# A change to a kernel

A Trainium2 kernel in Tile for eight cores. Each change is traced through the code before it is run; then its result is given, and at the end why.

## The inputs

From the reference program:

~~~python
D_MODEL = 2048
BATCH = 1
SEQ = 256
DEPTH = 1
GRID_W = 64
CTX_LEN = 256
N_HEADS_ATTN = 16
HEAD_DIM = 64
D_ATTN = N_HEADS_ATTN * HEAD_DIM
D_MIX = D_MODEL
D_CONV = D_MIX - D_ATTN
N_CONV_GROUPS = 16
CONV_WIDTH = 3
WIN_H = 8
WIN_W = 16
ROW_BLOCK = 2
D_FF = 5632
ROPE_BASE = 10000.0
EPS = 1e-6
N_MOD = 9
SPLITS = (D_ATTN, 2 * D_ATTN, 3 * D_ATTN, 3 * D_ATTN + D_CONV, 3 * D_ATTN + 2 * D_CONV)
D_IN = 3 * D_ATTN + 3 * D_CONV
kernel_name = "hybrid_na_shortconv_macaron_dit_layer"
_drawn_inputs = setup_float32
def setup_float32(seed: int = 0) -> dict:
    key = jax.random.key(0)
    ks = jax.random.split(key, 24)
    f32 = jnp.float32
    L, D = DEPTH, D_MODEL
    def nrm(k, shape, s):
        return jax.random.normal(k, shape, f32) * s
    def gain(k, shape):
        return 1.0 + 0.05 * jax.random.normal(k, shape, f32)
    return {
        "x": nrm(ks[0], (BATCH, SEQ, D), 1.0),
        "c": nrm(ks[1], (BATCH, D), 1.0),
        "ctx": nrm(ks[2], (BATCH, CTX_LEN, D), 1.0),
        "c_ctx": nrm(ks[3], (D,), 1.0),
        "w_ada": nrm(ks[4], (L, D, N_MOD * D), 0.5 * D ** -0.5),
        "b_ada": nrm(ks[5], (L, N_MOD * D), 0.02),
        "ff1_norm": gain(ks[6], (L, D)),
        "ff1_w_in": nrm(ks[7], (L, D, 2 * D_FF), D ** -0.5),
        "ff1_w_out": nrm(ks[8], (L, D_FF, D), D_FF ** -0.5),
        "mix_norm": gain(ks[9], (L, D)),
        "w_in": nrm(ks[10], (L, D, D_IN), D ** -0.5),
        "q_norm": gain(ks[11], (L, HEAD_DIM)),
        "k_norm": gain(ks[12], (L, HEAD_DIM)),
        "rpb": nrm(ks[13], (L, N_HEADS_ATTN, 2 * WIN_H - 1, 2 * WIN_W - 1), 0.1),
        "conv_w": nrm(ks[14], (L, CONV_WIDTH, D_CONV), CONV_WIDTH ** -0.5),
        "conv_b": nrm(ks[15], (L, D_CONV), 0.02),
        "out_norm_attn": gain(ks[16], (L, D_ATTN)),
        "out_norm_conv": gain(ks[17], (L, D_CONV)),
        "w_out": nrm(ks[18], (L, D_MIX, D), D_MIX ** -0.5),
        "ff2_norm": gain(ks[19], (L, D)),
        "ff2_w_in": nrm(ks[20], (L, D, 2 * D_FF), D ** -0.5),
        "ff2_w_out": nrm(ks[21], (L, D_FF, D), D_FF ** -0.5),
    }
def setup_float32(seed=0):
    import zlib
    import numpy as np
    out = dict(_drawn_inputs(seed))
    spreads = {}
    factors = {'ff1_norm': 7.116,
     'mix_norm': 2.911,
     'q_norm': 8.0,
     'k_norm': 8.0,
     'rpb': 40.716,
     'conv_b': 64.0,
     'out_norm_attn': 25.79,
     'out_norm_conv': 25.75,
     'ff2_norm': 8.0}
    for name, (base, spread) in spreads.items():
        noise = np.random.default_rng([zlib.crc32(name.encode()), seed]).standard_normal(out[name].shape)
        drawn = base * np.exp(spread * noise) if base else spread * noise
        out[name] = __import__('jax').numpy.asarray(drawn.astype(out[name].dtype))
    for name, factor in factors.items():
        out[name] = (out[name] * factor).astype(out[name].dtype)
    return out
def setup_inputs():
    return {k: jnp.asarray(v).astype(jnp.bfloat16) for k, v in setup_float32(0).items()}
~~~

## The kernel

This version passes the check below. Parts that the changes do not touch are left out, as marked.

~~~python
import numpy as np
import ml_dtypes
import concourse.bass as bass
import concourse.tile as tile
from concourse import mybir
BF = mybir.dt.bfloat16
F32 = mybir.dt.float32
F16 = mybir.dt.float16
HS = 2.0 ** -6
ALU = mybir.AluOpType
ACT = mybir.ActivationFunctionType
AX = mybir.AxisListType
GROUPS = [list(range(8))]
# ... lines 14 to 28 left out
def _tables():
# ... lines 30 to 38 left out
    kc = np.arange(64)
# ... lines 40 to 49 left out
def kernel(tc, ins, outs):
# ... lines 51 to 64 left out
    ):
        def T(shape, dt=F32, name=None, tag=None, pool=ap, **kw):
            return pool.tile(shape, dt, name=name, tag=tag or name, **kw)
        nbank = [0]
        rot = list(range(8))
        def PS(shape, dt=F32, bank=None):
            b = rot[nbank[0] % len(rot)] if bank is None else bank
            nbank[0] += bank is None
            return pp.tile(shape, dt, name=f"bank{b}", tag=f"bank{b}")
# ... lines 74 to 102 left out
        def load_ada(j, after=None):
# ... lines 104 to 109 left out
        for cc in range(2):
# ... lines 111 to 115 left out
        eyf = T([128, 128], F32, "eyf", pool=cp)
# ... lines 117 to 119 left out
        def load_ffin(v, nm, ks, ts, after=None):
# ... lines 121 to 129 left out
        ones = T([128, 128], BF, "ones", pool=cp)
# ... lines 131 to 180 left out
        pt = T([128, 32], F32, "pt", pool=cp)
# ... lines 182 to 184 left out
        def ada_mm(j, bank=None):
# ... lines 186 to 190 left out
        def bias2(j, b=None):
            src = (pt[:, 12:30] if b is None else b[:]).rearrange("p (c j) -> p j c", c=2)[:, j]
            return src.unsqueeze(2).to_broadcast([128, 2, 2])
        def ada_scale(j, grow, dst, mul=1.0, bank=None):
            ps = ada_mm(j, bank)
            t = T([128, 2, 2], F32, f"adat{j}")
            nc.vector.tensor_tensor(t[:], ps[:], bias2(j, pb1), ALU.add)
            g = pt[:, grow:grow + 2].unsqueeze(2).to_broadcast([128, 2, 2])
            if mul != 1.0:
                nc.vector.scalar_tensor_tensor(dst, t[:], float(mul), g, ALU.mult, ALU.mult)
            else:
                nc.vector.tensor_tensor(dst, t[:], g, ALU.mult)
        def ada_shift(j, dst, bank=None):
            ps = ada_mm(j, bank)
            nc.vector.tensor_tensor(dst, ps[:], bias2(j), ALU.add)
        def ada_gate(j, dst, mul):
            ps = ada_mm(j)
            nc.vector.tensor_tensor(dst, ps[:], bias2(j), ALU.add)
            if mul != 1.0:
                nc.vector.tensor_scalar(dst, dst, mul, None, ALU.mult)
        def ag(out, in_, pat, stream=None, extra=()):
            pairs = [(out, in_, pat)] + list(extra)
            with tc.collective(replica_groups=GROUPS, shared_outs=[o for o, _, _ in pairs], sems=1, stream=stream) as cc:
                (recv,) = cc.sems
                n = 0
                for o, i, p in pairs:
                    n += cc.remote_dma_broadcast_einops(o, i, remote_sem=recv, repeat=p, sizes={"a": 4, "p": 16} if "(a p)" in p else None)
                cc.wait_inc(recv, n, acquire=[o for o, _, _ in pairs])
        def ag2(out, in_, out2, in2, mid=None):
            with tc.collective(replica_groups=GROUPS, shared_outs=[out, out2], sems=2) as cc:
                r0, r1 = cc.sems
                n0 = cc.remote_dma_broadcast_einops(out, in_, remote_sem=r0, repeat="R p f -> S p R f")
                if mid:
                    mid()
                n1 = cc.remote_dma_broadcast_einops(out2, in2, remote_sem=r1, repeat="R p f -> S p R f")
                cc.wait_inc(r0, n0, acquire=[out])
                cc.wait_inc(r1, n1, acquire=[out2])
        def a2a(out, in_, stream=None):
            with tc.collective(replica_groups=GROUPS, shared_outs=[out], sems=1, stream=stream) as cc:
                (recv,) = cc.sems
                n = cc.remote_dma_broadcast_einops(out, in_, remote_sem=recv, rearrange="R p S f -> S p R f")
                cc.wait_inc(recv, n, acquire=[out])
        def keep_warm(n):
            ps = PS([128, 512], F32)
# ... lines 235 to 238 left out
        ada_scale(1, 0, m1s[:, :, 0:2])
        norm_b(xnT, 1, xt[1])
        ada_shift(0, m1s[:, :, 2:4])
        keep_warm(5)
        ag(m1[:].rearrange("p r h c -> p r (h c)"), m1s[:].rearrange("p h c -> p (h c)"), "R p f -> S p R f")
        rope = T([128, 2, 256], F16, "rope", pool=cp)
        nc.gpsimd.dma_start(out=rope[:].rearrange("p a b -> p (a b)"), in_=ropet[:, :])
        qkg = T([128, 2], BF, "qkg", pool=cp)
        for j, nm in enumerate(("q_norm", "k_norm")):
            for hh in range(2):
                nc.gpsimd.dma_start(out=qkg[hh * 64:(hh + 1) * 64, j:j + 1], in_=ins[nm][0].rearrange("(p o) -> p o", o=1))
        bias = T([128, 2, 2, 256], BF, "bias", pool=cp)
        rp = ins["rpb"]
        for qt in range(2):
            for h in range(2):
                for a in range(2):
                    off = h * 465 + (7 - (2 * qt + 1 - a)) * 31 + 15 - 63
                    src = bass.AP(rp[:].tensor, off, [[1, 64], [31, 4], [1, 64]])
                    nc.gpsimd.dma_start(out=bias[a * 64:(a + 1) * 64, qt, h, :].rearrange("p (r c) -> p r c", r=4), in_=src)
        def modulate_k(dst, src, mods, k, v):
            g, b = mods[:, k // 2, k % 2, v:v + 1], mods[:, k // 2, k % 2, 2 + v:3 + v]
            if k % 2:
                return nc.scalar.activation(dst, src, ACT.Identity, bias=b, scale=g)
            return nc.vector.tensor_scalar(dst, src, g, b, ALU.mult, ALU.add)
# ... lines 263 to 266 left out
        hidx = T([128, 6, 256], F16, "hidx")
        hidc = T([128, 6, 256], F16, "hidc")
# ... lines 269 to 274 left out
        def swiglu(dst, s, lo, hi):
            nc.vector.scalar_tensor_tensor(dst[0:64], lo, HS, s[0:64], ALU.mult, ALU.mult)
            if hi is not None:
                nc.vector.scalar_tensor_tensor(dst[64:128], hi, HS, s[64:128], ALU.mult, ALU.mult)
        nbank[0] = 0
        banks = [PS([128, 512], F32) for _ in range(6)]
        rot[:] = [6, 7]
# ... lines 282 to 286 left out
        ct = [T([128, 2048], BF, f"ct{i}", tag=f"rcv{i}") for i in range(2)]
# ... lines 288 to 292 left out
        csd = T([128, 2, 256], BF, "csd")
        nc.sync.dma_start(out=xs[:], in_=ins["x"][0].rearrange("(t p) c -> p t c", p=128)[:, :, bass.ds(pid * 256, 256)])
        nc.sync.dma_start(out=csd[:], in_=ins["ctx"][0].rearrange("(t p) c -> p t c", p=128)[:, :, bass.ds(pid * 256, 256)])
# ... lines 296 to 326 left out
        rot[:] = [6, 7, 5, 0, 1, 2, 3, 4]
# ... lines 328 to 335 left out
        class FFIn:
            def __init__(self, w, h, n, nm):
                self.w, self.h, self.n, self.nm = w, h, n, nm
                ps = PS([128, n], F32)
# ... lines 340 to 343 left out
            def pair(self, i, dst, dst5):
                n = self.n
                ps = PS([128, 2, n], F32)
# ... lines 347 to 358 left out
        for i in range(5):
            ffc.pair(i, hidc[:, i, :], hidc[:, 5, :])
            if i == 0:
                ada_gate(2, gate1[:], 0.5 / HS)
            elif i == 1:
                ada_scale(4, 2, g2[:], HS)
            elif i == 2:
                ada_shift(3, s2[:])
        w2 = []
        load_ffin(w2v, "w2_", range(6), w2)
        class FF2In:
            def __init__(self, w, h, n, nm):
                self.w, self.h, self.n, self.nm = w, h, n, nm
                ps = PS([128, n + 1], F32)
# ... lines 373 to 375 left out
            def begin(self, rb):
                n, self.rb, ps = self.n, rb, self.ps0
                bi = T([128, 1], F32, f"ffb5{self.nm}")
                nc.scalar.copy(bi[:], ps[:, n:n + 1])
                t = T([128, n], F32, f"fft5{self.nm}", tag="cgs")
# ... lines 381 to 383 left out
                nc.scalar.activation(self.s5[0:64], t[0:64], ACT.Silu, bias=bi[0:64], scale=1.0)
            def pair(self, i):
                n = self.n
                ps = PS([128, 2, n + 1], F32)
# ... lines 388 to 391 left out
            def finish(self, i, ps, dst, dst5):
                n = self.n
                bi = T([128, 2], F32, f"ffb{i % 3}")
                nc.scalar.copy(bi[:], ps[:, :, n])
                t = T([128, 2, n], F32, f"fft{i % 3}", tag=("ta0", "tb0", "tc0")[i % 3])
                nc.vector.tensor_tensor(t[:], ps[:, :, 0:n], self.rb.unsqueeze(1).to_broadcast([128, 2, n]), ALU.mult)
                s = T([128, n], F32, f"sil{i % 3}h", tag=f"sil{i % 2}")
                nc.scalar.activation(s[:], t[:, 0, :], ACT.Silu, bias=bi[:, 0:1], scale=1.0)
                nc.vector.scalar_tensor_tensor(dst[0:64], self.prev[0], self.prev[1], s[0:64], ALU.add, ALU.mult)
                nc.vector.scalar_tensor_tensor(dst[64:128], t[0:64, 1, :], bi[0:64, 1:2], s[64:128], ALU.add, ALU.mult)
                self.prev = (t[64:128, 1, :], bi[64:128, 1:2])
                if i == 4:
                    nc.vector.scalar_tensor_tensor(dst5[0:64], self.prev[0], self.prev[1], self.s5[0:64], ALU.add, ALU.mult)
        def shard_T(src, nm):
            o = T([128, 2, 256], F32, nm)
            ps = PS([128, 2, 256], BF)
            for h in range(2):
                for t in range(2):
                    nc.tensor.transpose(ps[:, h, t * 128:(t + 1) * 128], src[:, t, h * 128:(h + 1) * 128], ident)
            nc.vector.tensor_copy(o[:], ps[:])
            return o
        qg = T([128, 2], F32, "qg")
        nc.vector.tensor_copy(qg[:, 0:1], qkg[:, 0:1])
        nc.vector.tensor_scalar(qg[:, 1:2], qkg[:, 1:2], 8.0, None, ALU.mult)
        zp = T([128, 258], F16, "zp", tag="zp")
        nc.vector.memset(zp[:], 0.0)
        eps = {}
        for nm, v in (("d", HS * HS * EPS), ("h", 64 * EPS), ("o", EPS)):
            eps[nm] = T([128, 1], F32, f"eps{nm}")
# ... lines 421 to 426 stand in the diff
        cTs = shard_T(csd, "cTs")
        tap2 = T([128, 2, 128], BF, "tap2", tag="xs")
        tap = [tap2[:, 0, :], tap2[:, 1, :], T([128, 128], BF, "tap")[:]]
        for i in range(3):
            nc.vector.tensor_scalar(tap[i], ident, pt[:, 8 + i:9 + i], None, ALU.mult)
        def ff1_out_part(hid, half, snd, Ss):
            for S in Ss:
                d = S * 2 + half
                ps = PS([128, 256], F32)
                for k in range(6):
                    nc.tensor.matmul(ps[:], lhsT=w1o[k // 2][:, k % 2, d * 128:(d + 1) * 128], rhs=hid[:, k, :], start=(k == 0), stop=(k == 5))
                i = (nc.vector.tensor_copy if S % 2 else nc.scalar.copy)(snd[:, S, :], ps[:])
            return i
        def resid(dst, rcv, base, gate, fill=()):
            fill = list(fill) + [lambda: None] * 3
            nc.vector.tensor_tensor(rcv[:, 0:4, :], rcv[:, 0:4, :], rcv[:, 4:8, :], ALU.add)
            fill[0]()
            nc.vector.tensor_tensor(rcv[:, 0:2, :], rcv[:, 0:2, :], rcv[:, 2:4, :], ALU.add)
            fill[1]()
            nc.vector.tensor_tensor(rcv[:, 0, :], rcv[:, 0, :], rcv[:, 1, :], ALU.add)
            nc.vector.scalar_tensor_tensor(dst, rcv[:, 0, :], gate, base, ALU.mult, ALU.add)
        def stats_col(dst, srcs, n, bank=None, copy=None):
            m = n // 128
            ps = PS([128, m], F32, bank)
            for t in range(m):
                for i, q in enumerate(srcs):
                    nc.tensor.matmul(ps[:, t:t + 1], lhsT=q[:, t * 128:(t + 1) * 128], rhs=ones[:, 0:1], start=(i == 0), stop=(i == len(srcs) - 1))
            return (copy or nc.vector.tensor_copy)(dst, ps[:])
        def rstd_cols(r8, m, nm):
            r = T([128, m], F32, f"rc{nm}")
            nc.vector.tensor_reduce(r[:], r8.rearrange("p r m -> p m r"), AX.X, ALU.add)
            rsqrt(r[:], r[:], HS * HS / D, HS * HS * EPS, [128, m], f"c{nm}")
            return r
        def diags(r, m, first=0):
            dg = [T([128, 128], F32, f"dg{first + j}") for j in range(m)]
            for j in range(m):
                nc.vector.tensor_scalar(dg[j][:], eyf[:], r[:, j:j + 1], None, ALU.mult)
            return dg
        def bcast_diags(dst, dg, bank=None):
            ps = PS([128, len(dg), 128], F32, bank)
            for j, d in enumerate(dg):
                nc.tensor.matmul(ps[:, j, :], lhsT=onesf[:], rhs=d[:], start=True, stop=True)
            nc.scalar.copy(dst, ps[:])
        def bcast_cols(dst, r, m, nm):
            bcast_diags(dst, diags(r, m))
        FT = {"x": "xnT", "f0": "tok0", "f1": "tok1"}
        class Share:
            def __init__(self, n, nm):
                self.n, self.nm, self.m = n, nm, n // 128
                self.xb = T([128, 2, n + 2], F16, f"xb{nm}")
                self.sq = T([128, 2, n], BF, f"sq{nm}", tag="hsqq" if nm == "f1" else "sq")
                if nm == "c":
                    self.hf = [T([128, 8, n + 2], F16, f"full{nm}{h}", tag=("cnTa", "cnTb")[h]) for h in range(2)]
                    self.h = lambda k: self.hf[k % 2][:, k // 2, :]
                else:
                    self.full = T([128, 8, 2, n + 2], F16, f"full{nm}", tag=FT[nm])
                    self.h = lambda k: self.full[:, k // 2, k % 2, :]
                self.bufs()
            def shift(self, sh):
                nc.vector.tensor_copy(self.xb[:, :, self.n:self.n + 2], sh.unsqueeze(2).to_broadcast([128, 2, 2]))
            def half(self, h, x1, gm):
                i = nc.vector.tensor_scalar(self.xb[:, h, 0:self.n], x1, gm, None, ALU.mult)
                nc.scalar.activation(self.sq[:, h, :], x1, ACT.Square)
# ... lines 490 to 493 left out
            def stats(self, copy=None, bank=None):
                return stats_col(self.col[:], [self.sq[:, 0, :], self.sq[:, 1, :]], self.n, bank, copy=copy)
            def ap(self, h=None):
                if h is None:
                    return self.full[:].rearrange("p r h f -> p r (h f)"), self.xb[:].rearrange("p h f -> p (h f)")
                return self.hf[h][:], self.xb[:, h, :]
            def rstd(self):
                return rstd_cols(self.r8[:], self.m, self.nm)
        for qt in range(2):
            nc.vector.tensor_tensor(bias[:, qt], bias[:, qt], mask.unsqueeze(1).to_broadcast([128, 2, 256]), ALU.add)
        GA = "R p f -> S p R f"
        A2 = "R p S f -> S p R f"
        x1 = xTs
        x1c = cTs
# ... lines 508 to 511 left out
        rx = [T([128, 8, 256], F16, f"rcvx{h}", tag=f"rcv{h}") for h in range(2)]
        rc = [T([128, 8, 256], F16, f"rcvc{h}", tag=f"tok{h}") for h in range(2)]
        cx = tc.collective(replica_groups=GROUPS, sems=9,
                           shared_outs=[t[:] for t in rx + rc] + [shx.full[:], shx.r8[:], shc.hf[0][:], shc.hf[1][:], shc.r8[:]])
        cc = cx.__enter__()
        sm = cc.sems
        LO, HI = range(4), range(4, 8)
        def send(hid, half, rcv, sem, mid={}):
            snd = T([128, 8, 256], F16, f"snd{half}")
# ... lines 521 to 524 left out
            return cc.remote_dma_broadcast_einops(rcv[half][:], snd[:], remote_sem=sem, rearrange=A2)
        def rows(gate, name, dt, tag=None, gtag="sil0"):
            gbc = T([128, 2, 128], F32, "gbc", tag=gtag)
            for h in range(2):
                nc.vector.tensor_copy(gbc[:, h, :], gate[:, h, 0:1].to_broadcast([128, 128]))
            def fin():
                gps = PS([128, 256], F32)
                for h in range(2):
                    nc.tensor.matmul(gps[:, h * 128:(h + 1) * 128], lhsT=gbc[:, h, :], rhs=eyf[:], start=True, stop=True)
                o = T([128, 256], dt, name, tag=tag)
                nc.scalar.copy(o[:], gps[:])
# ... lines 536 to 538 left out
        n = send(hidx, 0, rx, sm[0])
        cc.wait_inc(sm[0], n, acquire=[rx[0][:]])
        grow = []
        def gate_wo(q):
            nc.vector.tensor_tensor(wo[:, q * 4:q * 4 + 4, :], wo[:, q * 4:q * 4 + 4, :], grow[0][:].unsqueeze(1).to_broadcast([128, 4, 256]), ALU.mult)
        n = send(hidx, 1, rx, sm[1], {3: lambda: ada_gate(5, gate2[:], 1.0), 5: lambda: grow.append(rows(gate2, "grow", F16)), 7: lambda: grow.insert(0, grow[0]())})
        resid(x1[:, 0, :], rx[0], xTs[:, 0, :], gate1[:, 0, 0:1])
        shx.half(0, x1[:, 0, :], g2[:, 0, 0:1])
        cc.wait_inc(sm[1], n, acquire=[rx[1][:]])
        def x_res():
            resid(x1[:, 1, :], rx[1], xTs[:, 1, :], gate1[:, 1, 0:1])
            shx.half(1, x1[:, 1, :], g2[:, 1, 0:1])
            o, i = shx.ap()
            return cc.remote_dma_broadcast_einops(o, i, remote_sem=sm[2], repeat=GA)
        nx = []
        nc0 = send(hidc, 0, rc, sm[4], {0: lambda: gate_wo(0), 1: lambda: gate_wo(1), 3: lambda: nx.append(x_res()),
                                        5: lambda: gate_wo(2), 6: lambda: gate_wo(3)})
        hmx = shx.h
        snd = T([128, 8, 256], F16, "snd1")
        ff1_out_part(hidc, 1, snd, range(1))
        shx.stats()
        nx.append(cc.remote_dma_broadcast_einops(shx.r8[:], shx.col[:], remote_sem=sm[3], repeat=GA))
        cc.wait_inc(sm[2], nx[0], acquire=[shx.full[:]])
        cc.wait_inc(sm[3], nx[1], acquire=[shx.r8[:]])
        snd_last = ff1_out_part(hidc, 1, snd, range(1, 8))
        nc1 = cc.remote_dma_broadcast_einops(rc[1][:], snd[:], remote_sem=sm[5], rearrange=A2)
        cc.wait_inc(sm[4], nc0, acquire=[rc[0][:]])
        def core_sum(r8, m, nm):
            r = T([128, m], F32, f"cs{nm}")
            last[0] = nc.vector.tensor_reduce(r[:], r8.rearrange("p r m -> p m r"), AX.X, ALU.add)
# ... lines 569 to 571 left out
        ars(rcx[:], rcx[:], HS * HS / D, "d")
        qT = T([128, 256], F16, "qT")
        kT = T([128, 512], F16, "kT")
        vv = T([128, 4, 128], BF, "vv")
        rbx = T([128, 256], F32, "rbx")
        def proj(s, h, ks=range(16), ps=None, bank=None):
            ks, ks0 = list(ks), 0
            ps = PS([128, 257], F32, bank) if ps is None else ps
            for k in ks:
                nc.tensor.matmul(ps[:], lhsT=wmix[s // 2][:, k, s % 2, :], rhs=h(k)[:, 0:257], start=(k == ks0), stop=(k == 15))
            return ps
        def scaled(ps, rb, nm, tag):
            b = T([128, 1], F32, f"b{nm}")
            if nm == "c1":
                nc.vector.tensor_scalar(b[:], ps[:, 256:257], HS, None, ALU.mult)
            else:
                (nc.vector.tensor_copy if nm in ("vc", "c0", "c2") else nc.scalar.copy)(b[:], ps[:, 256:257])
            t = T([128, 256], F32, f"t{nm}", tag=tag)
            nc.vector.tensor_tensor(t[:], ps[:, 0:256], rb, ALU.mult)
            return t, b
        def head_a(ps, rb, j, nm, tag, dt):
            t, b = scaled(ps, rb, nm, tag)
            sq = T([128, 256], BF, f"hsq{nm}")
            nc.scalar.activation(sq[:], t[:], ACT.Square, bias=b[:], scale=1.0)
            g = T([128, 256], dt, f"hg{nm}")
            nc.vector.tensor_scalar(g[:], t[:], b[:], qg[:, j:j + 1], ALU.add, ALU.mult)
            return g, sq
        def head_ss(sq, bank):
            ps = PS([128, 256], F32, bank)
            nc.tensor.matmul(ps[:], lhsT=blk, rhs=sq[:], start=True, stop=True)
            return ps
        def head_sqrt(ps, nm, tag):
            r = T([128, 256], F32, f"hr{nm}", tag=tag)
            ars(r[:], ps[:], 1.0, "h")
            return r
        def head_rot_mm(g, bank):
            ps = PS([128, 256], F32, bank)
            nc.tensor.matmul(ps[:], lhsT=perm16[:], rhs=g[:], start=True, stop=True)
            return ps
        def rot_a(g, ta):
            t1 = T([128, 256], F16, "rot1", tag=ta)
            nc.vector.tensor_tensor(t1[:], g[:], rope[:, 0, :], ALU.mult)
            return t1
        def rot_b(pr, tb):
            t2 = T([128, 256], F16, "rot2", tag=tb)
            nc.vector.tensor_tensor(t2[:], pr[:], rope[:, 1, :], ALU.mult)
            return t2
        def v_T(ps, rb, nm, tag, t0):
            t, b = scaled(ps, rb, nm, tag)
            vb = T([128, 256], BF, f"vb{nm}")
            if nm == "vc":
                nc.vector.tensor_scalar(vb[:], t[:], b[:], None, ALU.add)
            else:
                nc.scalar.activation(vb[:], t[:], ACT.Identity, bias=b[:], scale=1.0)
            def fin(bank):
                pv = PS([128, 2, 128], BF, bank)
                for tt in range(2):
                    nc.tensor.transpose(pv[:, tt, :], vb[:, tt * 128:(tt + 1) * 128], ident)
# ... lines 630 to 636 stand in the diff
            return lambda: nc.vector.tensor_scalar(dgx[j][:], eyf[:], rcx[:, j:j + 1], None, ALU.mult)
        resid(x1c[:, 0, :], rc[0], cTs[:, 0, :], gate1[:, 0, 1:2], [dgj(0), dgj(1)])
        shc.half(0, x1c[:, 0, :], g2[:, 0, 1:2])
# ... lines 640 to 655 stand in the diff
        cc.wait_inc(sm[8], n2, acquire=[shc.r8[:]])
        cx.__exit__(None, None, None)
        load_ffin(w2v, "w2_", range(7, 8), w2, after=here)
        load_ada(7)
        load_ada(6)
        DEPTH[0] = 3
        load_ffin(w2v, "w2_", range(8, 16), w2)
        DEPTH[0] = 2
        load_ada(8)
        w2o = [wp.tile([128, 2, 8, 256], BF, name=f"w2o{i}", tag=f"wq{i}") for i in range(3)]
# ... lines 666 to 703 stand in the diff
            hp = slice(h * 64, (h + 1) * 64)
            ks = slice(lo * 256, (lo + 1) * 256)
            nc.tensor.matmul(scb[u][:, ks], lhsT=qT[hp, qt * 128:(qt + 1) * 128], rhs=kT[hp, ks], start=False, stop=True, skip_group_check=True)
        mx = T([128, 2, 4], F32, "mx")
        nm = T([128, 4], F32, "nm")
        def lmax(i):
# ... lines 710 to 728 stand in the diff
        def soft_a(u):
            qt, h = u
            i = qt * 2 + h
            nc.vector.tensor_reduce(mx[:, 1, i:i + 1], scb[u][:, 256:512], AX.X, ALU.max, negate=True)
            nc.vector.tensor_tensor(nm[:, i:i + 1], mx[:, 0, i:i + 1], mx[:, 1, i:i + 1], ALU.min)
            nc.scalar.activation(prt[qt][:, h, :], scb[u][:], ACT.Exp, bias=nm[:, i:i + 1], accum_out=sums[:, i:i + 1])
        def soft_b(u):
            qt, h = u
            i = qt * 2 + h
            nc.vector.reciprocal(sums[:, i:i + 1], sums[:, i:i + 1])
            dgs[u] = T([128, 128], F16, f"sdg{i}")
            nc.vector.tensor_scalar(dgs[u][:], ident16[:], sums[:, i:i + 1], None, ALU.mult)
        def soft_c(u):
            qt, h = u
            ps = PS([128, 4, 128], F32, SB[qt * 2 + h])
            for kt in range(4):
                nc.tensor.matmul(ps[:, kt, :], lhsT=prt[qt][:, h, kt * 128:(kt + 1) * 128], rhs=dgs[u][:], start=True, stop=True)
            pT = T([128, 4, 128], F16, f"pT{qt}{h}", tag={(0, 0): "tb1", (1, 0): "rbc"}.get(u))
            return pT, ps
        def soft_d(u, pT):
            (nc.vector.tensor_copy if u[1] else nc.scalar.copy)(pT[0][:], pT[1][:])
            return pT[0]
        def pv(qt, pts):
            po = [PS([128, 128], F32, SB[qt * 2 + h]) for h in range(2)]
            for h in range(2):
                for kt in range(4):
                    nc.tensor.matmul(po[h][:], lhsT=vv[:, kt, :], rhs=pts[h][:, kt, :], start=(kt == 0), stop=(kt == 3))
            asn = T([128, 128], BF, f"asn{qt}")
            asq = T([128, 128], BF, f"asq{qt}")
            nc.scalar.activation(asn[0:64], po[0][0:64], ACT.Identity, scale=pt[0:64, 6:7])
            nc.vector.tensor_scalar(asn[64:128], po[1][64:128], pt[64:128, 6:7], None, ALU.mult)
            for h in range(2):
# ... lines 761 to 833 stand in the diff
            return ps
        def rcol(r8, m, nm):
            r = core_sum(r8[:], m, nm)
# ... lines 837 to 848 stand in the diff
                nc.tensor.transpose(px[:, h, :], x2tok[t][:, h * 128:(h + 1) * 128], eyf[:])
            for h in range(2):
                done = nc.vector.tensor_scalar(xb[t][:, h, 0:128], px[:, h, :], g3[:, h, 0:1], None, ALU.mult)
            n = gather([(ff[t][:].rearrange("p r h f -> p r (h f)"), xb[t][:].rearrange("p h f -> p (h f)"))], sm[3 + t])
            junk = T([128, 256], BF, f"jf{t}", tag="csq")
# ... lines 854 to 876 stand in the diff
            cc.wait_inc(sm[3 + t], nf[t], acquire=[ff[t][:], f8[t][:]])
        cx.__exit__(None, None, None)
        nc.scalar.activation(warm[:], g3[:, 0, 0:1], ACT.Silu)
        for k in range(5):
            bulk(w2o[k // 2][:, k % 2], w2ov[k * 128:(k + 1) * 128, :, bass.ds(pid * 256, 256)], after=xb_done if k == 0 else None)
        for r in range(8):
            bulk(w2l[r * 16:(r + 1) * 16], ins["ff2_w_out"][0, r * 704 + 640:(r + 1) * 704, :].rearrange("(a p) c -> p a c", p=16)[:, :, bass.ds(pid * 256, 256)])
        hid2, lo2 = [], []
        grows = rows(gate3, "gtok", F32, "yc", "rbx")
        rb2 = [T([128, 128], F32, f"rb2{t}") for t in range(2)]
        for t in range(2):
            hs = T([128, 5, 128], BF, f"hs{t}", tag=("hidx", "hidc")[t])
# ... lines 889 to 895 stand in the diff
                held.append((i, ff2.pair(i)))
                if i == 0 and t == 0:
                    continue
                if i == 1 - t:
                    if t == 0:
                        dgf = [diags(rstd_cols(f8[tt][:], 1, f"f{tt}"), 1, tt) for tt in range(2)]
                        bcast_diags(rb2[0][:].unsqueeze(1), dgf[0])
                    ff2.begin(rb2[t][:])
                for j, ps in held:
                    ff2.finish(j, ps, hs[:, j, :], ls)
                held = []
                if i == 2:
                    ag(hfa[0][:].rearrange("p r a f -> p r (a f)"), hs[:, 0:2, :].rearrange("p a f -> p (a f)"), "R p f -> S p R f",
                       extra=[(hfa[1][:].rearrange("p r a f -> p r (a f)"), hs[:, 2:3, :].rearrange("p a f -> p (a f)"), "R p f -> S p R f")])
                if i == 3 and t == 0:
                    bcast_diags(rb2[1][:].unsqueeze(1), dgf[1])
                if i == 4 and t == 0:
                    gtok = grows()
            ag(hf_[1][:].rearrange("p r a f -> p r (a f)"), hs[:, 3:5, :].rearrange("p a f -> p (a f)"), "R p f -> S p R f",
               extra=[(lf[:], ls[:], "R (a p) f -> S (R p) a f")])
            hid2.append(hf_)
            lo2.append(lf)
        for t in range(2):
            ps = PS([128, 256], F32)
# ... lines 920 to 922 left out
            for i, (l, r) in enumerate(seq):
# ... lines 924 to 927 left out
            nc.vector.tensor_tensor(ob[:], ot[:], x2tok[t][:], ALU.add)
            of = T([128, 8, 256], BF, f"of{t}", tag=f"rcv{t}")
            ag(of[:], ob[:], "R p f -> S p R f")
            nc.sync.dma_start(out=outs[0][0, t * 128:(t + 1) * 128, :], in_=of[:].rearrange("p r f -> p (r f)"))
~~~

## The check

Each version is built for the chip and then run in the instruction-level simulator with its race detector on. The run must end, and the outputs must be finite and agree with the reference within bounds. A version can fail by a data race, a semaphore race, a deadlock, NaN or inf, wrong values, a read of memory that it has not written, or a refusal by the build. The simulator fills memory that was never written with NaN and refuses most reads of bytes that still belong to an earlier tile. Tile gives a tile its slot at its first write; tiles of one tag take their slots in the order in which the code first writes them, while other ready work may be reordered; a deadlock over slots is found when the kernel is built.

## Change 1, to the kernel above

~~~diff
--- before.py
+++ after.py
@@ -421,6 +421,9 @@
             nc.vector.memset(eps[nm][:], v)
         def ars(dst, src, scale, nm):
             nc.scalar.activation(dst, src, ACT.Abs_reciprocal_sqrt, bias=eps[nm][:], scale=scale)
+        cgb = T([128, 2], F32, "cgb")
+        nc.vector.tensor_scalar(cgb[:, 0:1], pt[:, 7:8], 1.0 / HS, None, ALU.mult)
+        nc.vector.tensor_tensor(cgb[:, 1:2], pt[:, 7:8], pt[:, 11:12], ALU.mult)
         warm = T([128, 1], F32, "warm")
         ars(warm[:], ones[:, 0:1], 1.0, "o")
         xTs = shard_T(xs, "xTs")
@@ -630,7 +633,7 @@
                 return lambda: nc.scalar.copy(vv[:, t0:t0 + 2, :], pv[:])
             return fin
         BB = [rot[(nbank[0] + i) % 8] for i in range(8)]
-        qp = proj(0, hmx, bank=BB[0])
+        conv1 = proj(4, hmx, bank=BB[0])
         dgx = [T([128, 128], F32, f"dg{j}") for j in range(2)]
         load_ffin(w2v, "w2_", range(6, 7), w2, after=snd_last)
         def dgj(j):
@@ -640,16 +643,16 @@
         o, i = shc.ap(0)
         nh0 = cc.remote_dma_broadcast_einops(o, i, remote_sem=sm[6], repeat=GA)
         cc.wait_inc(sm[5], nc1, acquire=[rc[1][:]])
-        kp = proj(1, hmx, range(8), bank=BB[1])
+        conv2 = proj(5, hmx, range(8), bank=BB[1])
         bcast_diags(rbx[:].rearrange("p (a b) -> p a b", a=2), dgx, BB[2])
-        proj(1, hmx, range(8, 16), kp)
+        proj(5, hmx, range(8, 16), conv2)
         resid(x1c[:, 1, :], rc[1], cTs[:, 1, :], gate1[:, 1, 1:2])
         shc.half(1, x1c[:, 1, :], g2[:, 1, 1:2])
         o, i = shc.ap(1)
         nh1 = cc.remote_dma_broadcast_einops(o, i, remote_sem=sm[7], repeat=GA)
-        vp = proj(2, hmx, range(10), bank=BB[3])
+        conv0 = proj(3, hmx, range(12), bank=BB[3])
         here = shc.stats(nc.scalar.copy, BB[2])
-        proj(2, hmx, range(10, 16), vp)
+        proj(3, hmx, range(12, 16), conv0)
         n2 = cc.remote_dma_broadcast_einops(shc.r8[:], shc.col[:], remote_sem=sm[8], repeat=GA)
         cc.wait_inc(sm[6], nh0, acquire=[shc.hf[0][:]])
         cc.wait_inc(sm[7], nh1, acquire=[shc.hf[1][:]])
@@ -666,38 +669,78 @@
         w2l = wp.tile([128, 4, 256], BF, name="w2l", tag="w2l")
         w2ov = ins["ff2_w_out"][0].rearrange("(r f) c -> f r c", r=8)
         hmc = shc.h
-        gq, sqq = head_a(qp, rbx[:], 0, "q", "ta0", F16)
-        gk, sqk = head_a(kp, rbx[:], 1, "k", "ta1", F16)
-        t1q, t1k = rot_a(gq, "tb0"), rot_a(gk, "tb1")
-        vx_fin = v_T(vp, rbx[:], "vx", "ta0", 0)
-        kcp = proj(1, hmc, range(0, 16, 2), bank=BB[4])
-        prq = head_rot_mm(gq, BB[5])
-        ssq = head_ss(sqq, BB[2])
-        prk = head_rot_mm(gk, BB[6])
-        ssk = head_ss(sqk, BB[7])
-        vx_out = vx_fin(BB[3])
-        rq = head_sqrt(ssq, "q", "tc0")
-        t2q, t2k = rot_b(prq, "cgs"), rot_b(prk, "ta1")
+        cvf = T([128, 8, 256], BF, "cvf", tag="snd0")
+        c8 = T([128, 8, 2], F32, "c8")
+        ccol = T([128, 2], F32, "ccol")
+        cvs = T([128, 256], BF, "cvs")
+        csq = T([128, 256], BF, "csq")
+        af = [T([128, 8, 128], BF, f"af{qt}", tag=f"rcv{qt}") for qt in range(2)]
+        a8 = [T([128, 8, 1], F32, f"a8{qt}") for qt in range(2)]
+        acol = [T([128, 1], F32, f"acol{qt}") for qt in range(2)]
+        ff = [T([128, 8, 2, 130], F16, f"fullf{t}", tag=f"tok{t}") for t in range(2)]
+        f8 = [T([128, 8, 1], F32, f"r8f{t}") for t in range(2)]
+        xb = [T([128, 2, 130], F16, f"xbf{t}") for t in range(2)]
+        fcol = [T([128, 1], F32, f"colf{t}") for t in range(2)]
+        cx = tc.collective(replica_groups=GROUPS, shared_outs=[cvf[:], c8[:]] + [t[:] for t in af + a8 + ff + f8], sems=5)
+        cc = cx.__enter__()
+        sm = cc.sems
+        def gather(pairs, sem):
+            return sum(cc.remote_dma_broadcast_einops(o, i, remote_sem=sem, repeat=GA) for o, i in pairs)
+        c1t, c1b = scaled(conv1, rbx[:], "c1", "sil1")
+        nc.scalar.activation(c1t[:], c1t[:], ACT.Identity, bias=c1b[:], scale=HS)
+        c2t, c2b = scaled(conv2, rbx[:], "c2", "tc0")
+        c0t, c0b = scaled(conv0, rbx[:], "c0", "tb0")
+        nc.vector.scalar_tensor_tensor(zp[:, 1:257], c2t[:], c2b[:], c1t[:], ALU.add, ALU.mult)
+        qp = proj(0, hmx, range(8), bank=BB[4])
+        ypc = PS([128, 256], F32, BB[5])
+        for i in range(3):
+            nc.tensor.matmul(ypc[:], lhsT=tap[i], rhs=zp[:, i:i + 256], start=(i == 0), stop=(i == 2))
+        proj(0, hmx, range(8, 16), qp)
+        yc = T([128, 256], F32, "yc")
+        ycg = T([128, 256], F32, "ycg", tag="tc1")
+        nc.scalar.activation(ycg[:], ypc[:], ACT.Identity, bias=cgb[:, 1:2], scale=cgb[:, 0:1])
+        nc.vector.tensor_scalar(yc[:], ypc[:], 1.0 / HS, pt[:, 11:12], ALU.mult, ALU.add)
         rcc = core_sum(shc.r8[:], 2, "c")
         ars(rcc[:], rcc[:], HS * HS / D, "d")
+        nc.vector.scalar_tensor_tensor(cvs[:], c0t[:], c0b[:], ycg[:], ALU.add, ALU.mult)
+        nc.vector.scalar_tensor_tensor(yc[:], c0t[:], c0b[:], yc[:], ALU.add, ALU.mult)
+        nc.scalar.activation(csq[:], yc[:], ACT.Square)
+        gq, sqq = head_a(qp, rbx[:], 0, "q", "ta0", F16)
+        kp = proj(1, hmx, range(12), bank=BB[0])
+        stats_col(ccol[:], [csq[:]], 256, BB[5])
+        ncv = gather([(cvf[:], cvs[:]), (c8[:], ccol[:])], sm[2])
+        proj(1, hmx, range(12, 16), kp)
+        dgc = diags(rcc, 2)
+        t1q = rot_a(gq, "tb0")
+        prq = head_rot_mm(gq, BB[6])
+        ssq = head_ss(sqq, BB[2])
+        rbc = T([128, 256], F32, "rbc")
+        bcast_diags(rbc[:].rearrange("p (a b) -> p a b", a=2), dgc, BB[7])
+        gk, sqk = head_a(kp, rbx[:], 1, "k", "ta1", F16)
+        rq = head_sqrt(ssq, "q", "tc0")
+        kcp = proj(1, hmc, range(8), bank=BB[1])
+        prk = head_rot_mm(gk, BB[3])
+        ssk = head_ss(sqk, BB[5])
+        proj(1, hmc, range(8, 16), kcp)
+        t2q = rot_b(prq, "cgs")
+        t1k = rot_a(gk, "tb1")
+        nc.vector.tensor_tensor(t1q[:], t1q[:], t2q[:], ALU.add)
+        t2k = rot_b(prk, "ta1")
         rk = head_sqrt(ssk, "k", "tc1")
-        vx_out()
-        proj(1, hmc, range(1, 16, 2), kcp)
-        dgc = diags(rcc, 2)
-        rbc = T([128, 256], F32, "rbc")
-        bcast_diags(rbc[:].rearrange("p (a b) -> p a b", a=2), dgc, BB[0])
-        nc.vector.tensor_tensor(t1q[:], t1q[:], t2q[:], ALU.add)
+        nc.vector.tensor_tensor(qT[:], t1q[:], rq[:], ALU.mult)
         nc.gpsimd.tensor_tensor(t1k[:], t1k[:], t2k[:], ALU.add)
-        nc.vector.tensor_tensor(qT[:], t1q[:], rq[:], ALU.mult)
         nc.gpsimd.tensor_tensor(kT[:, 0:256], t1k[:], rk[:], ALU.mult)
-        gc, sqc_ = head_a(kcp, rbc[:], 1, "kc", "ta1", F32)
-        conv1 = proj(4, hmx, range(8), bank=BB[1])
+        gc, sqc_ = head_a(kcp, rbc[:], 1, "kc", "sil0", F32)
+        x1tok = [T([128, 256], F32, f"x1tok{t}", tag=("csd", "cTs")[t]) for t in range(2)]
+        pxt = PS([128, 2, 256], F32, BB[5])
+        for t in range(2):
+            for h in range(2):
+                nc.tensor.transpose(pxt[:, t, h * 128:(h + 1) * 128], x1[:, h, t * 128:(t + 1) * 128], eyf[:])
         g3 = T([128, 2, 2], F32, "g3")
         s3 = T([128, 2, 2], F32, "s3")
         gate3 = T([128, 2, 2], F32, "gate3")
-        yc = T([128, 256], F32, "yc")
         UNITS = [(qt, h) for qt in range(2) for h in range(2)]
-        SB = [BB[2], BB[5], BB[6], BB[7]]
+        SB = [BB[2], BB[6], BB[7], BB[3]]
         scb = {u: PS([128, 512], F32, SB[i]) for i, u in enumerate(UNITS)}
         def qk(u, lo):
             qt, h = u
@@ -710,19 +753,22 @@
             nc.vector.tensor_reduce(mx[:, 0, i:i + 1], scb[UNITS[i]][:, 0:256], AX.X, ALU.max, negate=True)
         for i, u in enumerate(UNITS):
             nc.tensor.matmul(scb[u][:, 0:256], lhsT=anti, rhs=bias[:, u[0], u[1], :], start=True, stop=False, skip_group_check=True)
+        for i, u in enumerate(UNITS):
             qk(u, 0)
-            if i == 1:
-                sskc = head_ss(sqc_, BB[0])
+        sskc = head_ss(sqc_, BB[1])
         rkc = head_sqrt(sskc, "kc", "tc1")
         nc.scalar.activation(warm[:], rkc[:, 0:1], ACT.Exp, scale=0.0)
         lmax(0)
+        lmax(1)
         nc.vector.tensor_tensor(kT[:, 256:512], gc[:], rkc[:], ALU.mult)
-        for i in (1, 2, 3):
+        for i in (2, 3):
             lmax(i)
-        proj(4, hmx, range(8, 16), conv1)
+        vp = proj(2, hmx, range(8), bank=BB[4])
         for u in UNITS:
             qk(u, 1)
-        vcp = proj(2, hmc, bank=BB[3])
+        proj(2, hmx, range(8, 16), vp)
+        for t in range(2):
+            nc.scalar.copy(x1tok[t][:], pxt[:, t, :])
         prt = [T([128, 2, 512], F16, f"pr{qt}", tag=("hidx", "hidc")[qt]) for qt in range(2)]
         sums = T([128, 4], F32, "sums")
         dgs = {}
@@ -761,73 +807,22 @@
                 hp = slice(h * 64, (h + 1) * 64)
                 nc.scalar.activation(asq[hp], po[h][hp], ACT.Square)
             return asn, asq
-        cvf = T([128, 8, 256], BF, "cvf", tag="snd0")
-        c8 = T([128, 8, 2], F32, "c8")
-        ccol = T([128, 2], F32, "ccol")
-        cvs = T([128, 256], BF, "cvs")
-        csq = T([128, 256], BF, "csq")
-        af = [T([128, 8, 128], BF, f"af{qt}", tag=f"rcv{qt}") for qt in range(2)]
-        a8 = [T([128, 8, 1], F32, f"a8{qt}") for qt in range(2)]
-        acol = [T([128, 1], F32, f"acol{qt}") for qt in range(2)]
-        ff = [T([128, 8, 2, 130], F16, f"fullf{t}", tag=f"tok{t}") for t in range(2)]
-        f8 = [T([128, 8, 1], F32, f"r8f{t}") for t in range(2)]
-        xb = [T([128, 2, 130], F16, f"xbf{t}") for t in range(2)]
-        fcol = [T([128, 1], F32, f"colf{t}") for t in range(2)]
-        cx = tc.collective(replica_groups=GROUPS, shared_outs=[cvf[:], c8[:]] + [t[:] for t in af + a8 + ff + f8], sems=5)
-        cc = cx.__enter__()
-        sm = cc.sems
-        def gather(pairs, sem):
-            return sum(cc.remote_dma_broadcast_einops(o, i, remote_sem=sem, repeat=GA) for o, i in pairs)
         for u in UNITS:
             soft_a(u)
-        c1t, c1b = scaled(conv1, rbx[:], "c1", "sil1")
+        vcp = proj(2, hmc, range(8), bank=BB[0])
         soft_b((0, 0))
+        vx_fin = v_T(vp, rbx[:], "vx", "ta0", 0)
         soft_b((0, 1))
-        vc_fin = v_T(vcp, rbc[:], "vc", "ta0", 2)
         soft_b((1, 0))
         p00, p01 = soft_c((0, 0)), soft_c((0, 1))
-        conv2 = proj(5, hmx, range(8), bank=BB[4])
-        vc_out = vc_fin(BB[3])
-        p00 = soft_d((0, 0), p00)
-        vc_out()
+        proj(2, hmc, range(8, 16), vcp)
         p01 = soft_d((0, 1), p01)
         soft_b((1, 1))
-        nc.scalar.activation(c1t[:], c1t[:], ACT.Identity, bias=c1b[:], scale=HS)
-        asn, asq = pv(0, (p00, p01))
+        vc_fin = v_T(vcp, rbc[:], "vc", "ta1", 2)
+        vx_out = vx_fin(BB[4])
         p10, p11 = soft_c((1, 0)), soft_c((1, 1))
-        proj(5, hmx, range(8, 16), conv2)
-        p10 = soft_d((1, 0), p10)
-        p11 = soft_d((1, 1), p11)
-        stats_col(acol[0][:], [asq[:]], 128, BB[3])
-        na = [gather([(af[0][:], asn[:]), (a8[0][:], acol[0][:])], sm[0])]
-        c2t, c2b = scaled(conv2, rbx[:], "c2", "tc0")
-        nc.vector.scalar_tensor_tensor(zp[:, 1:257], c2t[:], c2b[:], c1t[:], ALU.add, ALU.mult)
-        asn, asq = pv(1, (p10, p11))
-        conv0 = proj(3, hmx, range(8), bank=BB[0])
-        stats_col(acol[1][:], [asq[:]], 128, BB[3])
-        na.append(gather([(af[1][:], asn[:]), (a8[1][:], acol[1][:])], sm[1]))
-        ypc = PS([128, 256], F32, BB[1])
-        for i in range(3):
-            nc.tensor.matmul(ypc[:], lhsT=tap[i], rhs=zp[:, i:i + 256], start=(i == 0), stop=(i == 2))
-        nc.scalar.activation(yc[:], ypc[:], ACT.Identity, bias=pt[:, 11:12], scale=1.0 / HS)
-        proj(3, hmx, range(8, 16), conv0)
-        ars(warm[:], ones[:, 0:1], 1.0, "o")
-        c0t, c0b = scaled(conv0, rbx[:], "c0", "csd")
-        nc.vector.scalar_tensor_tensor(yc[:], c0t[:], c0b[:], yc[:], ALU.add, ALU.mult)
-        nc.vector.tensor_scalar(cvs[:], yc[:], pt[:, 7:8], None, ALU.mult)
-        nc.scalar.activation(csq[:], yc[:], ACT.Square)
-        x1tok = [T([128, 256], F32, f"x1tok{t}", tag=("tc1", "cTs")[t]) for t in range(2)]
-        pxt = PS([128, 2, 256], F32, BB[4])
-        for t in range(2):
-            for h in range(2):
-                nc.tensor.transpose(pxt[:, t, h * 128:(h + 1) * 128], x1[:, h, t * 128:(t + 1) * 128], eyf[:])
-        for t in range(2):
-            nc.scalar.copy(x1tok[t][:], pxt[:, t, :])
-        ada_scale(7, 4, g3[:], HS, BB[3])
-        stats_col(ccol[:], [csq[:]], 256, BB[0])
-        ncv = gather([(cvf[:], cvs[:]), (c8[:], ccol[:])], sm[2])
-        for t in range(2):
-            cc.wait_inc(sm[t], na[t], acquire=[af[t][:], a8[t][:]])
+        p00 = soft_d((0, 0), p00)
+        vx_out()
         def w_out_mm(s, src, tok, ps, rs=range(8)):
             for r in rs:
                 nc.tensor.matmul(ps[:], lhsT=src[:, r, tok], rhs=wo[:, s * 8 + r, :], start=(r == 0), stop=(r == 7))
@@ -837,12 +832,13 @@
             ars(r[:], r[:], 1.0 / 1024, "o")
             return r
         x2tok = x1tok
+        def x2_c(t, bank):
+            pc = w_out_mm(1, cvf, slice(t * 128, (t + 1) * 128), PS([128, 256], F32, bank))
+            return lambda: nc.vector.scalar_tensor_tensor(x2tok[t][:], pc[:], rcs[:, t:t + 1], x1tok[t][:], ALU.mult, ALU.add)
         def x2_a(t, bank):
             pa = w_out_mm(0, af[t], slice(0, 128), PS([128, 256], F32, bank))
             ra = rcol(a8[t], 1, f"a{t}")
-            nc.vector.scalar_tensor_tensor(x2tok[t][:], pa[:], ra[:, 0:1], x1tok[t][:], ALU.mult, ALU.add)
-        def x2_c(t, pc):
-            nc.vector.scalar_tensor_tensor(x2tok[t][:], pc[:], rcs[:, t:t + 1], x2tok[t][:], ALU.mult, ALU.add)
+            nc.vector.scalar_tensor_tensor(x2tok[t][:], pa[:], ra[:, 0:1], x2tok[t][:], ALU.mult, ALU.add)
         def x2_b(t, bank):
             px = PS([128, 2, 128], F32, bank)
             for h in range(2):
@@ -854,23 +850,35 @@
             nc.scalar.activation(junk[:], x2tok[t][:], ACT.Square, accum_out=fcol[t][:])
             nf.append(n + gather([(f8[t][:], fcol[t][:])], sm[3 + t]))
             return done
-        nf = []
+        nf, na = [], []
+        fin0 = x2_c(0, BB[5])
+        vc_out = vc_fin(BB[0])
+        vc_out()
+        p10 = soft_d((1, 0), p10)
+        p11 = soft_d((1, 1), p11)
+        for qt, pts in enumerate(((p00, p01), (p10, p11))):
+            asn, asq = pv(qt, pts)
+            if qt == 1:
+                ada_scale(7, 4, g3[:], HS, BB[4])
+            fin1 = fin0 if qt == 0 else x2_c(1, BB[0])
+            if qt == 0:
+                nc.scalar.activation(warm[:], sums[:, 0:1], ACT.Abs_reciprocal_sqrt, bias=eps["o"][:], scale=1.0)
+            stats_col(acol[qt][:], [asq[:]], 128, BB[1])
+            na.append(gather([(af[qt][:], asn[:]), (a8[qt][:], acol[qt][:])], sm[qt]))
+        cc.wait_inc(sm[2], ncv, acquire=[cvf[:], c8[:]])
+        rcs = rcol(c8, 2, "cv")
+        fin0()
+        fin1()
+        ada_shift(6, s3[:], BB[1])
+        for t in range(2):
+            nc.vector.tensor_copy(xb[t][:, :, 128:130], s3[:, :, 0].unsqueeze(2).to_broadcast([128, 2, 2]))
+        for t in range(2):
+            cc.wait_inc(sm[t], na[t], acquire=[af[t][:], a8[t][:]])
         x2_a(0, SB[0])
         x2_a(1, SB[1])
-        ada_shift(6, s3[:], BB[3])
-        for t in range(2):
-            nc.vector.tensor_copy(xb[t][:, :, 128:130], s3[:, :, 0].unsqueeze(2).to_broadcast([128, 2, 2]))
-        cc.wait_inc(sm[2], ncv, acquire=[cvf[:], c8[:]])
-        rcs = rcol(c8, 2, "cv")
-        pcs = [PS([128, 256], F32, SB[2 + t]) for t in range(2)]
-        w_out_mm(1, cvf, slice(0, 128), pcs[0])
-        x2_c(0, pcs[0])
-        w_out_mm(1, cvf, slice(128, 256), pcs[1], range(5))
-        xb_done = x2_b(0, BB[0])
-        w_out_mm(1, cvf, slice(128, 256), pcs[1], range(5, 8))
-        x2_c(1, pcs[1])
-        x2_b(1, BB[1])
-        rot[:] = [BB[i] for i in (4, 3, 2, 5, 6, 0, 7, 1)]
+        xb_done = x2_b(0, BB[4])
+        x2_b(1, BB[5])
+        rot[:] = [BB[i] for i in (0, 1, 7, 3, 2, 6, 4, 5)]
         nbank[0] = 0
         ada_gate(8, gate3[:], 0.5)
         for t in range(2):
@@ -889,7 +897,7 @@
             ls = T([64, 128], BF, f"ls{t}")
             hfa = [T([128, 8, 2, 128], BF, f"hfa{t}", tag=("xnT", "cnTa")[t]), T([128, 8, 1, 128], BF, f"hfc{t}", tag=("xTs", "cnTb")[t])]
             hf_ = [hfa, T([128, 8, 2, 128], BF, f"hfb{t}", tag=f"snd{t}")]
-            lf = T([128, 4, 128], BF, f"lf{t}", tag=("sq", "csd")[t])
+            lf = T([128, 4, 128], BF, f"lf{t}", tag=("sq", "tc1")[t])
             ff2 = FF2In(w2, ff[t][:].rearrange("p r h f -> p (r h) f"), 128, f"f{t}")
             held = []
             for i in range(5):
~~~

### Trace

1. The diff, hunk by hunk.
 - Hunk 1: adds `cgb` [128,2] F32, from `pt` columns 7 and 11.
 - Hunk 2: BB[0] now takes `conv1 = proj(4, ...)` instead of `qp`.
 - Hunk 3: BB[1] takes conv2 (s=5, split 8/8) and BB[3] takes conv0 (s=3, split 12/4). BB[2] keeps the `rbx` broadcast and `shc.stats`.
 - Hunk 4: the 5-semaphore collective (`cvf`, `c8`, `af`, `a8`, `ff`, `f8`) opens earlier. The conv branch comes first, and its gather on sm[2] stands ahead of the context k. Tags change: c0t to tb0, ycg on tc1, kc to sil0, x1tok[0] to csd. SB becomes BB[2], BB[6], BB[7], BB[3].
 - Hunk 5: bias matmuls are split from `qk`; `vp` moves to BB[4]; `x1tok` copies move here.
 - Hunk 6: the old conv block, ccol gather and collective opening go. So do the waits on sm[0] and sm[1] at that place. `vcp` goes to BB[0].
 - Hunk 7: `x2_c` now issues the cvf matmuls itself and returns the closing vector operation; `x2_a` adds onto x2tok.
 - Hunk 8: new tail, with `fin0`, pv loop, the sm[2] wait, sm[0]/sm[1] waits, `x2_a`, `x2_b` and a new `rot`.
 - Hunk 9: `lf1` moves from tag csd to tc1.

2. Does the folded gain change values? Formerly `cvs` was yc times pt[:,7], with yc = (c0+b)·(ypc/HS + pt[:,11]). Now `ycg` = ypc·(pt7/HS) + pt7·pt11, and `cvs` = (c0+b)·ycg, the same product. `csq` still squares the ungained yc. `cgb` is written on VectorE before its ScalarE reader, and [128,1] pointer operands are legal there.

3. Do the two readers of `ypc` collide in BB[5]? ScalarE writes `ycg` and VectorE writes `yc`, both reading one PSUM tile. The Trainium skill's PSUM page makes simultaneous access by two engines to one bank and quadrant an error. Both accesses are to one Tile tensor, and Tile serializes a same-bank pair of engines within a tensor. Closed.

4. Do PSUM slots follow a workable order?
 - BB[0]: conv1 is released by `scaled`, then kp by head_a, vcp by v_T, vc's transposes by `vc_out`, then x2_c(1).
 - BB[1]: conv2, kcp, sskc, the two acol statistics, then ada_shift 6.
 - BB[2]: rbx, shc.stats, ssq, scb[0], p00, po, x2_a(0).
 - BB[3]: conv0, prk, scb[3], p11, po.
 - BB[4]: qp, vp, vx transposes, ada_scale 7, x2_b(0).
 - BB[5]: ypc, ccol statistics, ssk, pxt, x2_c(0), x2_b(1).
 - BB[6]: prq, scb[1], p01, po, x2_a(1). BB[7]: rbc, scb[2], p10, po.
 Each last reader is coded before the next first write. For x2_c(0) the earlier tile is pxt, read by the x1tok copies before it. pxt is 2·256·4 = 2048 B, exactly a bank. No cycle.

5. Split projections: `start=(k == ks0)` has ks0 = 0, so the second halves do not restart. For conv0, k=0 starts, k=11 ends the first call, k=12 continues, and k=15 stops. Nothing else uses BB[3] in between. The kp 12/4 split behaves alike in BB[0].

6. SBUF tags.
 - tc0: c2t is consumed by zp before rq.
 - tb0: c0t is consumed by cvs and yc before t1q.
 - tc1: ycg, rk, rkc, then lf1; each is 256·4 or 4·128·2 = 1024 B.
 - csd: source csd feeds `shard_T`, then x1tok[0] keeps it to the end, which is why lf1 leaves.
 - tb1: pT00 follows t1k. rbc: pT10 is first written by `soft_d((1,0))`, after v_T for vc has read rbc.
 - snd0, rcv0/1 and tok0/1 reuse earlier send or receive buffers whose readers precede the early collective entry.
 No ordering cycle appears.

7. `vv` is written in columns 0:2 by `vx_out()` and 2:4 by `vc_out()`, both before the loop calls `pv`. `kT[:, 256:512]` is written before `qk(u, 1)`. These close on local dependencies.

8. Who writes `cvf` before its first read? The only producer is `ncv = gather([(cvf[:], cvs[:]), (c8[:], ccol[:])], sm[2])`. Each core broadcasts its 256 columns of rows into one r-slice of every core's cvf. So seven of eight slices on any core arrive by another core's DMA, and the local program learns of them only through sm[2].

9. Where is sm[2] awaited? The removed code had `cc.wait_inc(sm[2], ncv, acquire=[cvf[:], c8[:]])` ahead of `w_out_mm(1, cvf, ...)`. In the new text the only such line stands after the qt loop. Meanwhile the tail begins `fin0 = x2_c(0, BB[5])`. `x2_c` runs at once `pc = w_out_mm(1, cvf, slice(t * 128, (t + 1) * 128), ...)`; only the `scalar_tensor_tensor` is deferred in the lambda. Is the matmul perhaps in the lambda? No: `pc` is computed before `return`.

10. First trips by hand: r=0 reads `cvf[:, 0, 0:128]`, r=4 reads `cvf[:, 4, 0:128]`, r=7 reads `cvf[:, 7, 0:128]`, all with no earlier acquire. At qt=1 the call `x2_c(1, BB[0])` reads columns 128:256 of the same eight slices, again before the wait. Then come the wait, `rcs`, `fin0()` and `fin1()`. The final vector operations are covered; the 16 matmuls are not.

11. Could something else order them? `cc.wait_inc` on sm[0] and sm[1] stands later still, and each counts other buffers. Between the gather and fin0 no line waits for any peer in this collective. Local dependencies through `cvs`, `ccol` or the score banks order only this core's own work. The send is issued well before (k, context k, scores and softmax intervene), so data may well have landed by then. Elapsed time is no order, however: the Trainium skill's DMA page says that only the full completion count shows that the data has landed.

12. How would it surface? If the slices have landed, the values are finite and correct, and the detector still sees a remote DMA write and a PE read of the same SBUF bytes that nothing orders. If a slice were late, the read would meet bytes of snd0 or unwritten memory instead. The unordered pair holds on every schedule; the stale read needs a late peer.

13. Remaining places: `rot` lists all eight BB indices once. `c8` is read by `rcol` after the wait. `af` and `a8` are read by `x2_a` after their waits. `xb` shift columns precede `x2_b`. These hold.

14. Weighing: arithmetic, banks and tags hold, but the cvf reads in both `x2_c` calls precede the only acquire of cvf. The forecast is a data race on cvf, with a read of stale or unwritten bytes as the less likely first report.

Verdict before the run: it fails with a data race (chance of passing: 4 in 100).

### Result

The version failed with a data race.

~~~text
concourse.bass_interp.WorkerRaceCondition: Worker process crashed during simulation: 1 (exit code 1), 2 (exit code 1), 3 (exit code 1), 4 (exit code 1), 5 (exit code 1), 6 (exit code 1), 7 (exit code 1), 8 (exit code 1)
Worker 1 raised bass_rust.RaceCondition: Multi-core race on cvf_1570: prior op issued by core 0, current op issued by core 0 (detected on core 0)
READ(cvf_1570) without proper synchronization with prior op WRITE(cvf_1570) that updates collective_3_88 to 18, but this READ only waited on collective_3_88 >= 16.
Prior Instruction I-1661 :  PL RemoteDMABroadcastHostgenTriggerAnt wait:S[monotonic_255]>=R[Pool_monotonic_255_cnt] out=[dt.bfloat16@cvf_1570_set:[[2048, 128], [1, 2048]]] in=[dt.bfloat16@cvs_1573_set:[[256, 128], [1, 256]]] contiguous_bytes=512 remote_sem=104 remote_sem_name=collective_3_88 local_sem_update=SyncUpdate(sync_type='semaphore', id=130, ant_name='DMAHOSTGEN1_88', update_mode='sem-add-imm', update_value=16, update_reg=None) src_stride_d=0 src_stride_i=262144 src_stride_j=0 dst_stride_s=512 dst_stride_i=262144 dst_stride_j=0 dim_i=128 dim_j=1 dst_shared=False cce=0 cce_dtype=0 repli [cut]
Current Instruction I-4194 :  PE Ldweights wait:S[DMAHOSTGEN1_88]>=64 in=[dt.bfloat16@cvf_1570_set:[[2048, 128], [1, 128]]] tile_size=(128, 128) tile_position=(0, 0)  layer=timed_kernel
Prior Instruction Traceback:
File "kernel.py", line 711, in kernel
ncv = gather([(cvf[:], cvs[:]), (c8[:], ccol[:])], sm[2])
File "kernel.py", line 688, in gather
return sum(cc.remote_dma_broadcast_einops(o, i, remote_sem=sem, repeat=GA) for o, i in pairs)
File "kernel.py", line 688, in <genexpr>
return sum(cc.remote_dma_broadcast_einops(o, i, remote_sem=sem, repeat=GA) for o, i in pairs)
~~~

## Trying a fix

Steps 9 and 10 found it: I-4194, the PE Ldweights, reads `cvf` slice 0 under a `collective_3_88` count of 16, while the `ncv` gather, I-1661, takes it to 18. The acquire must precede `fin0 = x2_c(0, BB[5])`, which also covers `x2_c(1, BB[0])`.

~~~diff
--- before.py
+++ after.py
@@ -852,4 +852,5 @@
             return done
         nf, na = [], []
+        cc.wait_inc(sm[2], ncv, acquire=[cvf[:], c8[:]])
         fin0 = x2_c(0, BB[5])
         vc_out = vc_fin(BB[0])
@@ -866,5 +867,4 @@
             stats_col(acol[qt][:], [asq[:]], 128, BB[1])
             na.append(gather([(af[qt][:], asn[:]), (a8[qt][:], acol[qt][:])], sm[qt]))
-        cc.wait_inc(sm[2], ncv, acquire=[cvf[:], c8[:]])
         rcs = rcol(c8, 2, "cv")
         fin0()
~~~

Both `x2_c` calls and `rcol` now come after the one acquire, so every read of `cvf` and `c8` waits for the full count. The new risk is TensorE waiting for peers before the `pv` matmuls. Their sends on `sm[2]` need only `cvs` and `ccol`, made earlier on each core, so no cycle forms. The announced total is unchanged. What remains is a second fault that the first hid, in the many changed tags or banks. Chance of passing: 87 in 100.

The patched version passed the check.

The run confirms that acquiring `cvf` ahead of both `x2_c` calls removes the race; the patched version was not run on a chip. It cures the fault and keeps the change. The `x2_c` matmuls, and whatever TensorE has queued behind them, now wait for the peers' data; their earlier start was the fault itself. "Need only `cvs` and `ccol`" is too narrow: a push into `cvf`, `tag="snd0"`, also needs each receiver's old `snd0` reads done. The printed code shows no other place to mend.

## Why change 1 failed

By default `cc.wait_inc` executes nothing: it declares that the semaphore will gain a count, and this core's later reads and writes of the buffers in `acquire=` wait for the count. Before the change the acquire stood ahead of every `w_out_mm(1, cvf, ...)`.

On a chip this harms too (not run): the matmuls can read slices still in flight, and the DMA page says only the full count shows that data has landed.

The trace in hindsight. The forecast was right. Steps 9 and 10 decided it, and both hold: `pc` is computed before `return`, so 8 matmuls in each of two `x2_c` calls precede the only acquire. Step 8 stressed the seven slices from other cores, while the message names core 0's own broadcast, which rests on the same sm[2] count. The doubt in steps 12 and 14 about the first report is settled: the race came first. Steps 4 to 6 on banks, split projections and tags are supported by the patched version, which moves only the wait and passes, as far as the simulator goes.

To carry over. When matmuls that stood after a wait are moved into a helper that issues them at once and returns a closure, check that the `wait_inc` acquiring its gathered operand is coded before the helper's call, not merely before the closure's.
